# A change to a kernel

A Trainium2 kernel in Tile. Each change is traced through the code before it is run; then its result is given, and at the end why.

## The inputs

From the reference program:

~~~python
D_MODEL = 1024
BATCH = 1
SEQ = 512
DEPTH = 1
D_PLE = 256
HEAD_DIM = 64
ROPE_DIM = HEAD_DIM // 4
ROPE_THETA = 500000.0
N_HEADS_A = 8
N_HEADS_B = 8
WIDTH_A = N_HEADS_A * HEAD_DIM
WIDTH_B = N_HEADS_B * HEAD_DIM
N_IDX_HEADS = 8
IDX_DIM = 64
TOPK_MAX = 256
Q_BLOCK = 128
EPS = 1e-6
NEG = -1e30
SPLITS = (WIDTH_A, HEAD_DIM, HEAD_DIM, WIDTH_A,
          N_IDX_HEADS * IDX_DIM, IDX_DIM, N_IDX_HEADS,
          WIDTH_B, WIDTH_B, WIDTH_B, N_HEADS_B, WIDTH_B)
D_IN = sum(SPLITS)
ROPE_THETA_2 = 10000.0
BLOCK = 128
SWA_HEADS = 8
SWA_KV_HEADS = 2
SWA_GROUP = SWA_HEADS // SWA_KV_HEADS
WINDOW = 128
MLA_HEADS = 8
MLA_NOPE_DIM = 64
MLA_ROPE_DIM = 32
MLA_V_DIM = 64
MLA_QK_DIM = MLA_NOPE_DIM + MLA_ROPE_DIM
Q_LORA_RANK = 384
KV_LORA_RANK = 256
D_FF = -(-8 * D_MODEL // (3 * 256)) * 256
IN_WIDTH = int(sum(IN_SIZES))
IN_OFFSETS = [int(v) for v in np.cumsum(IN_SIZES)[:-1]]
_drawn_inputs = setup_inputs
def setup_inputs(seed=0):
    out = dict(first_inputs(seed))
    for name, value in second_inputs(seed + 1).items():
        if name != "x":
            out[name + "_2"] = value
    return out
def setup_inputs(seed=0):
    import zlib
    import numpy as np
    out = dict(_drawn_inputs(seed))
    spreads = {}
    factors = {'g_post': 4.427,
     'g_ple': 4.707,
     'mix_norm_g_2': 8.0,
     'swa_sinks_2': 182.463,
     'q_norm_g_2': 8.0,
     'kv_norm_g_2': 8.0,
     'ffn_norm_g_2': 5.708,
     'final_norm_g_2': 23.931}
    for name, (base, spread) in spreads.items():
        noise = np.random.default_rng([zlib.crc32(name.encode()), seed]).standard_normal(out[name].shape)
        drawn = base * np.exp(spread * noise) if base else spread * noise
        out[name] = __import__('jax').numpy.asarray(drawn.astype(out[name].dtype))
    for name, factor in factors.items():
        out[name] = (out[name] * factor).astype(out[name].dtype)
    return out
~~~

## The kernel

This version passes the check below. Parts that the changes do not touch are left out, as marked.

~~~python
import itertools
from contextlib import ExitStack
import numpy as np
import concourse.bass as bass
import concourse.tile as tile
from concourse import mybir
from concourse._compat import with_exitstack
from concourse.masks import make_identity
F32 = mybir.dt.float32
FR = mybir.dt.float32r
AF = mybir.ActivationFunctionType
OP = mybir.AluOpType
PSUM = bass.MemoryType.PSUM
S = 512
D = 1024
NB = 4
# ... lines 17 to 29 left out
):
    nc = tc.nc
    pool = ctx.enter_context(tc.tile_pool(name="sb", bufs=1))
    psum = ctx.enter_context(tc.tile_pool(name="ps", bufs=1, space=PSUM))
    def unit(name, tag, shape=None, dt=FR):
        return pool.tile(shape or [128, 8, 512], dt, name=name, tag=tag)
# ... lines 36 to 40 left out
        return pool.tile([128, 512], F32, name="att", tag="att", bufs=1)
# ... lines 42 to 45 left out
    def t_bank(name="T"):
        return psum.tile([128, 4, 128], F32, name=name, tag="T", bufs=2)
    def s_bank(name="S"):
        return psum.tile([128, 512], F32, name=name, tag="S", bufs=2)
    def av_bank(name="AV"):
        return psum.tile([128, 512], F32, name=name, tag="AV", bufs=1)
    def blk(i):
        return slice(i * 128, (i + 1) * 128)
    NORM = "pool"
# ... lines 55 to 64 stand in the diff
    nc.gpsimd.memset(causal, 0.0)
    nc.gpsimd.affine_select(out=causal[:, 384:], in_=causal[:, 384:], pattern=[[-1, 128]],
# ... lines 67 to 69 left out
    ropes = {0: pool.tile([128, NB, 16], F32, name="rope0", tag="rope")}
    xs = unit("xs", "U3", [128, NB, 1024], F32)
# ... lines 72 to 76 left out
    specs = {
# ... lines 78 to 100 left out
        "q2": ([(w_in_2, 0, 512, 0)], 8),
        "kv2": ([(w_in_2, 512, 256, 0)], 8),
        "ql": ([(w_in_2, 768, 384, 0)], 8),
        "kvl": ([(w_in_2, 1152, 288, 0)], 8),
        "ga0": ([(w_in_2, 1440, 512, 0)], 8),
# ... lines 106 to 117 stand in the diff
        "o21": ([(w_out_2, 512, 512, 0)], 8),
    }
# ... lines 120 to 124 left out
        specs[f"dn{i}"] = ([(w_down_2, 512 * i, 512, 0)], 22)
    stream, first_of = [], {}
# ... lines 127 to 142 stand in the diff
        while len(ws) <= min(i, len(stream) - 1):
# ... lines 144 to 169 stand in the diff
        elif order == "head":
            blocks = [list(range(min(2, ng)))] + [[g] for g in range(2, ng)]
# ... lines 172 to 175 left out
        ps = {}
        for bi, b in enumerate(blocks):
# ... lines 178 to 180 left out
            for si, (t, n0, nn) in enumerate(subs):
                if t not in ps:
                    ps[t] = s_bank("mm") if t == 3 and order != "all" else mm_bank()
                for g in b:
                    k0, nk = ks[g]
                    convert_to(f0 + g)
                    wh, wl = ws[f0 + g]
                    for j in range(nk):
                        kc = k0 + j
                        ah, al = act(kc)
                        first, last = kc == 0, kc == nkc - 1
                        if tok:
                            o = ps[t][:, :ncols]
                            seq = [(ah[:, blk(t)], wh[:, j, :ncols]), (ah[:, blk(t)], wl[:, j, :ncols]),
                                   (al[:, blk(t)], wh[:, j, :ncols])]
                        else:
                            c = slice(t * 128, (t + 1) * 128)
                            o = ps[t][:, n0:n0 + nn]
                            seq = [(wh[:, j, c], ah[:, n0:n0 + nn]), (wh[:, j, c], al[:, n0:n0 + nn]),
                                   (wl[:, j, c], ah[:, n0:n0 + nn])]
                        for i, (x_, m) in enumerate(seq):
                            nc.tensor.matmul(o, x_, m, start=first and i == 0 and n0 == 0, stop=last and i == 2)
# ... lines 203 to 240 stand in the diff
        if scale is None:
            nc.scalar.copy(hi, src)
            nc.vector.tensor_sub(lo, src, hi.bitcast(F32))
        else:
            nc.scalar.activation(hi, src, AF.Copy, scale=scale)
            nc.vector.scalar_tensor_tensor(lo, src, scale, hi.bitcast(F32), op0=OP.mult, op1=OP.subtract)
# ... lines 247 to 252 left out
    def to_T(src, n, hh, hl, tb):
        for c in range(0, n, 4):
            m = min(4, n - c)
            T = t_bank()
            for i in range(m):
                nc.tensor.transpose(T[:, i, :], src[:, blk(c + i)], ident)
            split(hh[:, c:c + m, blk(tb)], hl[:, c:c + m, blk(tb)], T[:, :m, :])
# ... lines 260 to 264 left out
        nc.vector.scalar_tensor_tensor(xn, xt, r, gb, op0=OP.mult, op1=OP.mult)
        to_T(xn, 8, hh, hl, tb)
    def rope_into(dst, src, c0, half, tb, heads, tmp=None):
        rope = ropes[0 if c0 == 0 else 1]
        c = c0 if c0 == 0 else c0 - 16
        cos = rope[:, tb, c:c + half][:, None, :].to_broadcast([128, heads, half])
        sin = rope[:, tb, c + half:c + 2 * half][:, None, :].to_broadcast([128, heads, half])
        n = heads * half
        t = p2("ropet", [128, 512]) if tmp is None else tmp
        a = [t[:, i * n:(i + 1) * n].rearrange("p (h d) -> p h d", d=half) for i in range(2)]
        nc.vector.tensor_mul(a[0], src[:, :, half:2 * half], sin)
        nc.vector.tensor_mul(a[1], src[:, :, 0:half], sin)
        nc.vector.tensor_mul(dst[:, :, 0:half], src[:, :, 0:half], cos)
        nc.vector.tensor_mul(dst[:, :, half:2 * half], src[:, :, half:2 * half], cos)
        nc.vector.tensor_sub(dst[:, :, 0:half], dst[:, :, 0:half], a[0])
        nc.vector.tensor_add(dst[:, :, half:2 * half], dst[:, :, half:2 * half], a[1])
    def q_stack(qs, T, tb, scale=None):
# ... lines 282 to 291 left out
    def softmax_step(Sb, n, mask, sink=None, cq=None):
        P = p2("P")
        nm = small("nm")
        mark[0] = nc.vector.tensor_tensor_reduce(P[:, :n], Sb[:, :n], mask, op0=OP.add, op1=OP.min, scale=1.0,
                                                 scalar=3e38 if sink is None else sink[0], accum_out=nm).ins
# ... lines 297 to 312 left out
        return P
    class Step:
# ... lines 315 to 330 stand in the diff
            self.P[qb] = softmax_step(Sb, n, mask_of(qb), **soft(qb))
        def do_turn(self, qb, keys, groups, pt_tiles):
            g = groups(qb)
            if g not in self.pt:
                self.pt[g] = pt_tiles(g)
            ph, pl, place = self.pt[g]
            P = self.P.pop(qb)
            T = t_bank()
# ... lines 339 to 342 left out
        def do_values(self, qb, groups, value_plan):
# ... lines 344 to 348 left out
            ph, pl, _ = self.pt.pop(g)
# ... lines 350 to 357 left out
    class Pair:
        def __init__(self, then):
            self.then, self.att = then, None
        def head_done(self, AV, o):
            if o == 0:
                self.att = att_tile()
            att = self.att
            a, b = (slice(0, 64), slice(64, 128)) if o == 0 else (slice(64, 128), slice(0, 64))
            nc.scalar.copy(att[a, :], AV[b, :])
            nc.vector.tensor_add(att[a, :], AV[a, :], att[a, :])
            if o == 1:
                self.then(att)
    def causal_tiles(g):
        if g == 0:
            ph = pool.tile([128, 2, 256], FR, name="ph0", tag="ph0", bufs=1)
            pl = pool.tile([128, 2, 256], FR, name="pl0", tag="pl0", bufs=1)
        else:
            ph, pl = q4("ph", [128, 4, 256], FR), q4("pl", [128, 4, 256], FR)
        return ph, pl, lambda qb, T: [(lambda t: t[:, :qb + 1, blk(qb % 2)], T[:, :qb + 1, :])]
# ... lines 377 to 386 stand in the diff
            k0 = max(0, qb - 1)
            return [(lambda t, kb=kb: t[:, kb, blk(qb - kb)], T[:, kb - k0, :]) for kb in range(k0, qb + 1)]
        return ph, pl, place
    def window_head(h, qk, v, pair, mask_of, sink):
        return Head(h, qk, v, pair, mask_of, lambda qb: {"sink": sink},
                    lambda qb: range(max(0, qb - 1), qb + 1), lambda qb: 0, window_tiles,
                    lambda g: [(kb, kb * 128, slice(0, 256 if kb < 3 else 128)) for kb in (0, 2, 1, 3)]).steps
    def v_split(V, src):
        nc.scalar.copy(V[:, :, 0, :], src)
        nc.vector.tensor_sub(V[:, :, 1, :], src, V[:, :, 0, :].bitcast(F32))
    def silu_gate(dst, ps):
        th = p2("th")
        nc.scalar.activation(th, ps, AF.Tanh, scale=0.5)
        nc.vector.scalar_tensor_tensor(dst, th, 1.0, ps, op0=OP.add, op1=OP.mult)
    hh, hl = unit("hh", "U0"), unit("hl", "U1")
    for tb in range(NB):
        nc.sync.dma_start(xs[:, tb, :], xv[:, tb, :])
        if tb == 0:
            gb = g_bcast(g_pre)
        convert_to(tb)
# ... lines 407 to 413 stand in the diff
    bfb = pool.tile([128, 8], F32, name="bfb", tag="bfb")
    nc.sync.dma_start(bfb, bass.AP(tensor=b_forget.tensor, offset=b_forget.offset, ap=[[0, 128], [1, 8]]))
    def ev_misc(tb, ps):
        t = p2("misc")
        nc.scalar.copy(t[:, :208], ps)
        kk = t[:, 0:128].rearrange("p (h d) -> p h d", d=64)
        st = t[:, 256:512].rearrange("p (h a d) -> p h a d", h=2, a=2)
        nc.gpsimd.tensor_copy(st[:, :, 0, 16:], kk[:, :, 16:])
        rope_into(st[:, :, 0, :], kk, 0, 8, tb, 2, t[:, 208:240])
        nc.vector.tensor_copy(st[:, :, 1, :], st[:, :, 0, :])
# ... lines 424 to 430 stand in the diff
        nc.gpsimd.tensor_add(fz[:, tb, :], t[:, 200:208], bfb)
    qi = unit("qi", "U2")
    def ev_rope_q(qs, scale):
        def f(tb, ps):
            st = p2("qst")
            s3 = st.rearrange("p (h d) -> p h d", d=64)
            p3 = ps.rearrange("p (h d) -> p h d", d=64)
            nc.scalar.copy(s3[:, :, 16:], p3[:, :, 16:])
            rope_into(s3, p3, 0, 8, tb, 8)
            T = t_bank()
            for i in range(4):
                nc.tensor.transpose(T[:, i, :], st[:, blk(i)], ident)
            q_stack(qs, T, tb, scale)
# ... lines 444 to 446 left out
    qb_ = unit("qb", "U3")
# ... lines 448 to 472 left out
    for tb in range(NB):
# ... lines 474 to 481 left out
    T = t_bank()
    for tb in range(NB):
        nc.tensor.transpose(T[:16, tb, :], chl[:, tb * 8:tb * 8 + 8, :].bitcast(F32).rearrange("p h s -> p (h s)"),
                            ident)
    ct = pool.tile([16, 512], FR, name="ct", tag="ct")
    nc.scalar.copy(ct, T[:16].rearrange("p a b -> p (a b)"))
# ... lines 488 to 492 left out
                            base=1, channel_multiplier=-1)
# ... lines 494 to 507 stand in the diff
    def ev_gate(au):
        def f(c, ps):
            th = p2("th")
            nc.scalar.activation(th, ps, AF.Tanh, scale=0.5)
            nc.vector.scalar_tensor_tensor(au[:, 4 + c, :], th, 1.0, ps, op0=OP.add, op1=OP.mult)
# ... lines 513 to 527 stand in the diff
            nc.vector.scalar_tensor_tensor(sc, rl[:, :n], wi[:, qb, h:h + 1], causal[:, 512 - n:],
                                           op0=OP.mult, op1=OP.subtract)
        else:
# ... lines 531 to 538 stand in the diff
        for r in range(TOPK // 8):
# ... lines 540 to 545 left out
            side.append(rnd)
    run(product("vb", H, ev_vb, True, "all"), TOPK_EVERY)
    run(product("gate_b", H, ev_gate(ab), False), TOPK_EVERY)
    def fox_qk(h):
        def f(Sb, qb, k0, n):
# ... lines 551 to 557 stand in the diff
        nc.vector.scalar_tensor_tensor(att, att, 0.5, au[:, 4 + pi, :].bitcast(F32), op0=OP.mult, op1=OP.mult)
        split(au[:, pi, :], au[:, 4 + pi, :], att)
    def ev_tanh(dst, g):
        def f(c, ps):
            nc.scalar.activation(dst[:, 4 * g + c, :], ps, AF.Tanh, scale=0.5)
        return f
    ta = unit("ta", "U2", dt=F32)
    steps = []
    for pi in range(4):
        pair = Pair(lambda att, pi=pi: half_gated(att, ab, pi))
# ... lines 568 to 575 stand in the diff
    run(product("gate_a", H, ev_gate(aa), False), 2)
    while side:
        side.pop(0)()
    acc = unit("acc", "U5", dt=F32)
    def ev_yb(g):
        def f(c, ps):
            d = acc[:, 4 * g + c, :]
            nc.vector.scalar_tensor_tensor(d, d, 1.0, ps, op0=OP.add, op1=OP.mult)
        return f
    AB = lambda kc: (ab[:, kc, :], ab[:, 4 + kc, :])
    steps = []
    for pi in range(4):
# ... lines 588 to 599 stand in the diff
            i = 4 * g + c
            t = p2("ya")
            nc.vector.scalar_tensor_tensor(t, ta[:, i, :], 1.0, ps, op0=OP.add, op1=OP.mult)
            nc.vector.tensor_add(t, t, acc[:, i, :])
            split(mh[:, i, :], ml[:, i, :], t, 0.5)
        return f
    for g in range(2):
        run(product(f"ya{g}", lambda kc: (aa[:, kc, :], aa[:, 4 + kc, :]), ev_ya(g), False))
    ob = unit("ob", "U2", [128, NB, 1024], F32)
    xr = unit("xr", "U5", [128, NB, 1024], F32)
    for tb in range(NB):
# ... lines 611 to 616 left out
    def rstd2(ss, n, f=1.0):
        v = small("var")
        nc.gpsimd.tensor_scalar(v, ss[:, 0:1], 1.0 / n, EPS / (f * f), op0=OP.mult, op1=OP.add)
        nc.gpsimd.tensor_scalar(v, ss[:, 1:2], 1.0 / n, v, op0=OP.mult, op1=OP.add)
        r = small("rstd")
        nc.gpsimd.tensor_tensor(r, v, mhalf, op=OP.pow)
# ... lines 623 to 631 stand in the diff
            nc.vector.tensor_mul(ob[:, tb, 512 * nh:512 * nh + 512], ps, gb[:, 512 * nh:512 * nh + 512])
            sum_sq(ps, ssq[:, tb, nh:nh + 1])
            if nh == 1:
                nc.vector.scalar_tensor_tensor(xr[:, tb, :], ob[:, tb, :], rstd2(ssq[:, tb, :], D), xr[:, tb, :],
                                               op0=OP.mult, op1=OP.add)
                to_T(xr[:, tb, :], 8, x2h, x2l, tb)
        return f
    run(product("out0", pair_act(mh, ml), ev_out(0), True))
    run(product("out1", pair_act(mh, ml), ev_out(1), True, "tail"))
    eb = unit("eb", "U4", [128, NB, 1024], F32)
    def ev_e(nh):
        def f(tb, ps):
# ... lines 644 to 650 stand in the diff
    gple, gmix = gs[:, 0, :], gs[:, 1, :]
    h2h, h2l = unit("h2h", "U3"), unit("h2l", "U6")
    ssg = pool.tile([128, NB, 2], F32, name="ssg", tag="ssg")
    x3d = tc.dram_tile([S, D], F32, name="x3d")
    x3v = x3d.rearrange("(b p) d -> p b d", p=128)
    def ev_pg(nh):
# ... lines 657 to 675 left out
    H2 = pair_act(h2h, h2l)
    ropes[1] = pool.tile([128, NB, 96], F32, name="rope1", tag="ct")
    nc.sync.dma_start(ropes[1], rope_tab[:, 16:112].rearrange("(b p) c -> p b c", p=128))
    bk = pool.tile([128, 384], F32, name="bk", tag="va")
    band = bk[:, :256]
    kr = bk[:, 256:].rearrange("p (b d) -> p b d", d=32)
    nc.gpsimd.memset(band, 0.0)
    nc.gpsimd.affine_select(out=band[:, :128], in_=band[:, :128], pattern=[[1, 128]],
                            compare_op=OP.is_ge, fill=BIG, base=-1, channel_multiplier=-1)
# ... lines 685 to 692 stand in the diff
    nc.vector.tensor_scalar(sk[:, 1, :], sk[:, 0, :], -1.0, None, op0=OP.mult)
    def ev_q2(tb, ps):
        st = p2("qst")
        rope_into(st.rearrange("p (h d) -> p h d", d=64), ps.rearrange("p (h d) -> p h d", d=64), 16, 32, tb, 8)
        T = t_bank()
        for i in range(4):
            nc.tensor.transpose(T[:, i, :], st[:, blk(i)], ident)
        q_stack(q2, T, tb, -0.125)
    def ev_kv2(tb, ps):
        st = p2("kst", [128, 2, 2, 64])
        rope_into(st[:, :, 0, :], ps[:, 0:128].rearrange("p (h d) -> p h d", d=64), 16, 32, tb, 2)
        nc.vector.tensor_copy(st[:, :, 1, :], st[:, :, 0, :])
# ... lines 705 to 712 stand in the diff
    for t, g, n in ((gq, q_norm_g_2, 384), (gkv, kv_norm_g_2, 256)):
        nc.sync.dma_start(t[:, :n], bass.AP(tensor=g.tensor, offset=g.offset, ap=[[0, 128], [1, n]]))
    cq = unit("cq", "U4")
    ckl = pool.tile([128, 2, 512], FR, name="ckl", tag="idx")
    def lat_norm(ps, n, g, hh_, hl_, tb):
        st = p2("lat")
        ss = small("ss")
        nc.scalar.activation(st[:, :n], ps, AF.Square, accum_out=ss)
        r = rstd(ss, n)
        nc.vector.scalar_tensor_tensor(st[:, :n], ps, r, g, op0=OP.mult, op1=OP.mult)
        to_T(st, n // 128, hh_, hl_, tb)
    def ev_ql(tb, ps):
        lat_norm(ps, 384, gq[:, :384], cq[:, 0:3], cq[:, 3:6], tb)
    def ev_kvl(tb, ps):
        lat_norm(ps[:, :256], 256, gkv[:, :256], cq[:, 6:8], ckl, tb)
        rope_into(kr[:, tb:tb + 1, :], ps[:, 256:288].rearrange("p (h d) -> p h d", h=1), 80, 16, tb, 1)
# ... lines 729 to 806 stand in the diff
            i = 4 * g + c
            t = p2("ym")
            nc.vector.scalar_tensor_tensor(t, tb2[:, i, :], 1.0, ps, op0=OP.add, op1=OP.mult)
            nc.vector.tensor_add(t, t, ta2[:, i, :])
            split(yh[:, i, :], yl[:, i, :], t, 0.5)
# ... lines 812 to 815 left out
    for tb in range(NB):
# ... lines 817 to 820 left out
        def f(tb, ps):
            xx = x4[:, tb, 512 * nh:512 * nh + 512]
            nc.vector.tensor_add(xx, xx, ps)
            if nh == 1:
                norm_T(x4[:, tb, :], gffn, h3h, h3l, tb)
        return f
    run(product("o20", pair_act(yh, yl), ev_o2(0), True))
    run(product("o21", pair_act(yh, yl), ev_o2(1), True, "all"))
# ... lines 829 to 832 left out
    places = ["U5", "U2", "U4", "U6"]
# ... lines 834 to 843 stand in the diff
            f4 = [q4("fa4", [128, 2, 512], FR) for _ in range(2)]
            f4.append(pool.tile([128, 2, 512], FR, name="fa4", tag="idx"))
            f4 = [(t[:, 0, :], t[:, 1, :]) for t in f4] + [(p2("fa4", dt=FR), p2("fa4", dt=FR))]
        def place(i):
            if i < 16:
# ... lines 849 to 857 stand in the diff
        run(product(f"fg{gi}", H3, ev_g, False, "head" if gi == 0 else "mid", n, gi == 0))
        run(product(f"fu{gi}", H3, ev_u, False, "mid", n))
    gfin = None
    ssf = pool.tile([128, NB], F32, name="ssf", tag="ssf")
    ov = out.rearrange("(b p) d -> p b d", p=128)
    gfin = unit("gfin", "U0", [128, 4, 1024], F32)
# ... lines 864 to 866 left out
        def f(tb, ps):
            xx = x4[:, tb, 512 * nh:512 * nh + 512]
            nc.vector.tensor_add(xx, xx, ps)
            if nh == 1:
                o = gfin[:, 1 + tb % 3, :]
                nc.scalar.activation(o, x4[:, tb, :], AF.Square, accum_out=ssf[:, tb:tb + 1])
                r = rstd(ssf[:, tb:tb + 1], D)
                nc.vector.scalar_tensor_tensor(o, x4[:, tb, :], r, gfin[:, 0, :], op0=OP.mult, op1=OP.mult)
                nc.sync.dma_start(ov[:, tb, :], o)
        return f
    for nh in range(2):
# ... lines 878 to 898 left out
    for fr in (fa, f64, f32_):
# ... lines 900 to 902 left out
def kernel(**inputs):
# ... lines 904 to 907 left out
    for name in _INS:
        a = np.ascontiguousarray(np.asarray(inputs[name]).reshape(_SHAPES[name]))
        arrays[f"in_{name}_dram"] = a
        args.append(nc.dram_tensor(f"in_{name}_dram", a.shape, mybir.dt.from_np(a.dtype), kind="ExternalInput").ap())
    tab = _rope_tables()
    arrays["rope_tab_dram"] = tab
    args.append(nc.dram_tensor("rope_tab_dram", tab.shape, F32, kind="ExternalInput").ap())
    args.append(nc.dram_tensor("out_0_dram", (S, D), F32, kind="ExternalOutput").ap())
# ... lines 916 to 919 left out
~~~

## The check

Each version is built for the chip and then run in the instruction-level simulator with its race detector on. The run must end, and the outputs must be finite and agree with the reference within bounds. A version can fail by a data race, a semaphore race, a deadlock, NaN or inf, wrong values, a read of memory that it has not written, or a refusal by the build. The simulator fills memory that was never written with NaN and refuses most reads of bytes that still belong to an earlier tile. Tile gives a tile its slot at its first write; tiles of one tag take their slots in the order in which the code first writes them, while other ready work may be reordered; a deadlock over slots is found when the kernel is built.

## Change 1, to the kernel above

~~~diff
--- before.py
+++ after.py
@@ -55,10 +55,14 @@
     TOPK_EVERY = 3
     FOX_EVERY = 3
     Q2O = "all"
+    IDX = (1.5, 2, 2, 0.5)
+    LATE = 3
     FOX = (2.0, 2, 2, 1.0)
     DSA = (2.75, 2, 2, 0.5)
-    SWA = (4.1, 3, 2, 0.5)
-    MLA = (0.85, 3, 2, 0.3)
+    SWN = 26
+    SWA = (4.9, 3, 2, 0.5)
+    SWB = (1.6, 3, 2, 0.5)
+    MLA = (1.8, 3, 2, 0.3)
     ident = pool.tile([128, 128], F32, name="ident", tag="ident")
     make_identity(nc, ident)
     causal = pool.tile([128, 512], F32, name="causal", tag="causal")
@@ -106,12 +110,18 @@
         "ga1": ([(w_in_2, 1952, 512, 0)], 8),
         "gb0": ([(w_in_2, 2464, 512, 0)], 8),
         "gb1": ([(w_in_2, 2976, 512, 0)], 8),
-        "uq0": ([(w_uq_2, 0, 384, 0)], 3),
-        "ukv0": ([(w_ukv_2, 0, 512, 0)], 2),
-        "os0": ([(w_o_swa_2, 0, 512, 0)], 4),
-        "ukv1": ([(w_ukv_2, 512, 512, 0)], 2),
-        "uq1": ([(w_uq_2, 384, 384, 0)], 3),
-        "os1": ([(w_o_swa_2, 512, 512, 0)], 4),
+        "uq0": ([(w_uq_2, 0, 192, 0)], 3),
+        "ukv0": ([(w_ukv_2, 0, 256, 0)], 2),
+        "uq1": ([(w_uq_2, 192, 192, 0)], 3),
+        "ukv1": ([(w_ukv_2, 256, 256, 0)], 2),
+        "os0": ([(w_o_swa_2, 0, 256, 0)], 4),
+        "uq2": ([(w_uq_2, 384, 192, 0)], 3),
+        "ukv2": ([(w_ukv_2, 512, 256, 0)], 2),
+        "os1": ([(w_o_swa_2, 256, 256, 0)], 4),
+        "uq3": ([(w_uq_2, 576, 192, 0)], 3),
+        "ukv3": ([(w_ukv_2, 768, 256, 0)], 2),
+        "os2": ([(w_o_swa_2, 512, 256, 0)], 4),
+        "os3": ([(w_o_swa_2, 768, 256, 0)], 4),
         "om0": ([(w_o_mla_2, 0, 512, 0)], 4),
         "om1": ([(w_o_mla_2, 512, 512, 0)], 4),
         "o20": ([(w_out_2, 0, 512, 0)], 8),
@@ -127,16 +137,19 @@
     for name, (pieces, nkc) in specs.items():
         first_of[name] = len(stream)
         ncols = sum(q[2] for q in pieces)
-        stream += [(pieces, k, min(2, nkc - k), ncols) for k in range(0, nkc, 2)]
+        step = 1024 // ncols
+        stream += [(pieces, k, min(step, nkc - k), ncols) for k in range(0, nkc, step)]
     raws, ws = [], []
     fine = [False]
+    spent, upto = set(), [0]
     def load_to(i):
         while len(raws) <= min(i, len(stream) - 1):
             pieces, k0, nk, ncols = stream[len(raws)]
-            raw = pool.tile([128, 2, 512], F32, name="raw", tag="raw", bufs=2)
+            raw = pool.tile([128, 1024], F32, name="raw", tag="raw", bufs=2)
+            raw = raw[:, :nk * ncols].rearrange("p (k c) -> p k c", c=ncols)
             for w, c0, n, at in pieces:
                 nc.sync.dma_start(
-                    raw[:, :nk, at:at + n],
+                    raw[:, :, at:at + n],
                     w[k0 * 128:(k0 + nk) * 128, c0:c0 + n].rearrange("(k p) c -> p k c", p=128))
             raws.append(raw)
     def convert_to(i):
@@ -144,26 +157,36 @@
             load_to(len(ws))
             pieces, k0, nk, ncols = stream[len(ws)]
             raw = raws[len(ws)]
-            hi = pool.tile([128, 2, 512], FR, name="wh", tag="wh", bufs=4)
-            lo = pool.tile([128, 2, 512], FR, name="wl", tag="wl", bufs=4)
-            for js in ([slice(j, j + 1) for j in range(nk)] if fine[0] else [slice(0, nk)]):
-                nc.scalar.copy(hi[:, js, :ncols], raw[:, js, :ncols])
-                mark[0] = nc.vector.tensor_sub(lo[:, js, :ncols], raw[:, js, :ncols],
-                                               hi[:, js, :ncols].bitcast(F32)).ins
+            hi, lo = [pool.tile([128, 1024], FR, name=t, tag=t, bufs=4)[:, :nk * ncols].rearrange(
+                "p (k c) -> p k c", c=ncols) for t in ("wh", "wl")]
+            cut = (nk + 1) // 2 if fine[0] else nk
+            for js in [slice(j, min(nk, j + cut)) for j in range(0, nk, cut)]:
+                nc.scalar.copy(hi[:, js], raw[:, js])
+                mark[0] = nc.vector.tensor_sub(lo[:, js], raw[:, js], hi[:, js].bitcast(F32)).ins
             ws.append((hi, lo))
     def used(i):
-        convert_to(i + 4)
-        load_to(i + 6)
+        spent.add(i)
+        while upto[0] in spent:
+            upto[0] += 1
+        convert_to(upto[0] + 3)
+        load_to(upto[0] + 5)
     side = []
     mark = [None]
     def side_task():
         with tc.issue_after(mark[0]):
             side.pop(0)()
+    late, done = [], set()
+    def tick(n=1):
+        for e in late:
+            e[0] -= n
+        while late and late[0][0] <= 0:
+            late.pop(0)[1]()
     def product(name, act, evac, tok, order="mid", parts=4, halves=False):
         pieces, nkc = specs[name]
         ncols = sum(q[2] for q in pieces)
         f0 = first_of[name]
-        ks = [(k, min(2, nkc - k)) for k in range(0, nkc, 2)]
+        step = 1024 // ncols
+        ks = [(k, min(step, nkc - k)) for k in range(0, nkc, step)]
         ng = len(ks)
         if order == "mid":
             blocks = [[g] for g in range(ng)]
@@ -203,38 +226,67 @@
                         if si == len(subs) - 1 and j == nk - 1:
                             used(f0 + g)
                         if last and nn == S:
-                            evac(t, ps[t][:, :ncols] if tok else ps[t])
-                        yield
+                            rest = evac(t, ps[t][:, :ncols] if tok else ps[t])
+                            if rest:
+                                late.append([LATE, rest])
+                        yield ncols / 512 if tok else nn / 512
+                        tick(ncols / 512 if tok else nn / 512)
+        late.append([late[-1][0] if late else 0, lambda: done.add(name)])
+        tick(0)
     def run(gen, every=0):
         for i, _ in enumerate(gen):
             if every and side and i % every == every - 1:
                 side_task()
+        tick(LATE)
+    def weave(a, b):
+        owed = {a: 0.0, b: 0.0}
+        while owed:
+            for g in sorted(owed, key=owed.get):
+                c = next(g, None)
+                if c is None:
+                    del owed[g]
+                    break
+                if c:
+                    owed[g] += c
+                    yield c
+                    break
+            else:
+                yield 0
     def taker(*gens):
         g = itertools.chain(*gens)
         owed = [0.0]
         def take(n):
             owed[0] += n
-            while owed[0] >= 1:
-                owed[0] -= 1
-                if next(g, g) is g:
+            while owed[0] > 0:
+                c = next(g, None)
+                if not c:
+                    tick(LATE)
                     owed[0] = 0
+                else:
+                    owed[0] -= c
         return take
-    def interleave(steps, take, per, lag=2, vlag=2, fr=0.5, every=0):
+    def interleave(steps, take, every=0):
         fine[0] = True
+        end = max(t + p[1] + p[2] for t, (_, p) in enumerate(steps))
         with tc.manual_schedule(engines={mybir.EngineType.PE}):
-            for t in range(len(steps) + lag + vlag):
+            for t in range(end + 1):
+                per, _, _, fr = steps[min(t, len(steps) - 1)][1]
                 if t < len(steps):
-                    steps[t].scores()
+                    steps[t][0].scores(take)
                 take(per * fr)
-                if 0 <= t - lag - vlag < len(steps):
-                    steps[t - lag - vlag].values()
-                if 0 <= t - lag < len(steps):
-                    steps[t - lag].turn()
+                for u, (st, p) in enumerate(steps):
+                    if u + p[1] + p[2] == t:
+                        st.values()
+                for u, (st, p) in enumerate(steps):
+                    if u + p[1] == t:
+                        st.turn()
                 if every and side and t % every == every - 1:
                     side_task()
                 take(per * (1 - fr))
             take(1e9)
         fine[0] = False
+    def paced(steps, pace):
+        return [(st, pace) for st in steps]
     def pair_act(hh, hl):
         return lambda kc: (hh[:, kc, :], hl[:, kc, :])
     def split(hi, lo, src, scale=None):
@@ -315,16 +367,19 @@
         def __init__(self, scores, turn, values):
             self.scores, self.turn, self.values = scores, turn, values
     class Head:
-        def __init__(self, h, qk, v, pair, mask_of, soft, keys, groups, pt_tiles, value_plan):
+        def __init__(self, h, qk, v, pair, mask_of, soft, keys, groups, pt_tiles, value_plan, needs=frozenset()):
+            self.needs = needs
             self.h, self.qk, self.v, self.pair = h, qk, v, pair
             self.P, self.pt, self.av = {}, {}, None
             self.steps = []
             for qb in range(NB):
                 self.steps.append(Step(
-                    lambda qb=qb: self.do_scores(qb, keys(qb), mask_of, soft),
+                    lambda take, qb=qb: self.do_scores(take, qb, keys(qb), mask_of, soft),
                     lambda qb=qb: self.do_turn(qb, keys(qb), groups, pt_tiles),
                     lambda qb=qb: self.do_values(qb, groups, value_plan)))
-        def do_scores(self, qb, keys, mask_of, soft):
+        def do_scores(self, take, qb, keys, mask_of, soft):
+            while not self.needs <= done:
+                take(1)
             Sb = s_bank()
             n = len(keys) * 128
             self.qk(Sb, qb, keys[0] * 128, n)
@@ -377,10 +432,10 @@
     def causal_plan(g):
         return [(kb, g * 256 + (128 if kb == 2 * g + 1 else 0), slice(128 if kb == 2 * g + 1 else 0, 256))
                 for kb in range(2 * g + 2)]
-    def causal_head(h, qk, v, pair, mask_of=None, cq_of=None):
+    def causal_head(h, qk, v, pair, mask_of=None, cq_of=None, needs=frozenset()):
         return Head(h, qk, v, pair, mask_of or (lambda qb: causal[:, 384 - qb * 128:]),
                     (lambda qb: {"cq": cq_of(qb)}) if cq_of else (lambda qb: {}),
-                    lambda qb: range(qb + 1), lambda qb: qb // 2, causal_tiles, causal_plan).steps
+                    lambda qb: range(qb + 1), lambda qb: qb // 2, causal_tiles, causal_plan, needs).steps
     def window_tiles(g):
         ph, pl = q4("ph", [128, 4, 256], FR), q4("pl", [128, 4, 256], FR)
         def place(qb, T):
@@ -407,7 +462,7 @@
     for tb in range(NB):
         norm_T(xs[:, tb, :], gb, hh, hl, tb)
     H = pair_act(hh, hl)
-    kik = pool.tile([128, 4, 512], FR, name="kik", tag="V1")
+    kik = [pool.tile([128, 2, 512], FR, name="kik", tag=f"V{2 + i}") for i in range(2)]
     va = pool.tile([128, NB, 128], FR, name="va", tag="va")
     wi = pool.tile([128, NB, 8], F32, name="wi", tag="wi")
     fz = pool.tile([128, NB, 8], F32, name="fz", tag="fz")
@@ -424,7 +479,8 @@
         T = t_bank()
         for i in range(2):
             nc.tensor.transpose(T[:, i, :], st[:, i].rearrange("p a d -> p (a d)"), ident)
-        split(kik[:, 0::2, blk(tb)], kik[:, 1::2, blk(tb)], T[:, :2, :])
+        for i in range(2):
+            split(kik[i][:, 0, blk(tb)], kik[i][:, 1, blk(tb)], T[:, i, :])
         nc.scalar.copy(va[:, tb, 0:64], t[:, 128:192])
         nc.gpsimd.tensor_sub(va[:, tb, 64:128], t[:, 128:192], va[:, tb, 0:64].bitcast(F32))
         nc.scalar.activation(wi[:, tb, :], t[:, 192:200], AF.Copy, scale=8.0 ** -0.5 * 64.0 ** -0.5)
@@ -494,14 +550,14 @@
     sel = pool.tile([16, 8], FR, name="sel", tag="sel")
     nc.vector.tensor_copy(sel, self_)
     kb_ = unit("kb", "U4")
-    kbl = pool.tile([128, 4, 512], FR, name="kbl", tag="V0")
+    kbl = [pool.tile([128, 2, 512], FR, name="kbl", tag=f"V{i}") for i in range(2)]
     vb = unit("vb", "U5", [128, NB, 8, 2, 64])
     ab = unit("ab", "U6")
     def ev_kb(c, ps):
         for o in range(2):
             a, b = (slice(0, 64), slice(64, 128)) if o == 0 else (slice(64, 128), slice(0, 64))
             nc.scalar.copy(kb_[a, 2 * c + o, :], ps[a, :])
-            nc.vector.tensor_sub(kbl[a, c, :], ps[a, :], kb_[a, 2 * c + o, :].bitcast(F32))
+            nc.vector.tensor_sub(kbl[c // 2][a, c % 2, :], ps[a, :], kb_[a, 2 * c + o, :].bitcast(F32))
             nc.scalar.copy(kb_[b, 2 * c + o, :], ps[a, :])
     def ev_vb(tb, ps):
         v_split(vb[:, tb], ps.rearrange("p (h d) -> p h d", d=64))
@@ -513,15 +569,15 @@
         return f
     mk = pool.tile([128, 1152], F32, name="mk", tag="idx")
     moff = {1: 0, 2: 256, 3: 640}
-    def qk_shared(qs, kt, i, h, Sb, qb, k0, n):
+    def qk_shared(qs, kt, h, Sb, qb, k0, n):
         b = 64 * (h % 2)
-        nc.tensor.matmul(Sb[:, :n], qs[:, h, blk(qb)], kt[:, i, k0:k0 + n], start=True, stop=False)
-        nc.tensor.matmul(Sb[:, :n], qs[b:b + 64, h, blk(qb)], kt[b:b + 64, i + 1, k0:k0 + n], start=False, stop=True)
+        nc.tensor.matmul(Sb[:, :n], qs[:, h, blk(qb)], kt[:, 0, k0:k0 + n], start=True, stop=False)
+        nc.tensor.matmul(Sb[:, :n], qs[b:b + 64, h, blk(qb)], kt[b:b + 64, 1, k0:k0 + n], start=False, stop=True)
     def index_step(qb, h):
         n = (qb + 1) * 128
         sc = mk[:, moff[qb]:moff[qb] + n]
         Sb = s_bank()
-        qk_shared(qi, kik, 0, h, Sb, qb, 0, n)
+        qk_shared(qi, kik[0], h, Sb, qb, 0, n)
         rl = p2("rl")
         nc.scalar.activation(rl[:, :n], Sb[:, :n], AF.Relu)
         if h == 0:
@@ -531,8 +587,9 @@
             nc.vector.scalar_tensor_tensor(sc, rl[:, :n], wi[:, qb, h:h + 1], sc, op0=OP.mult, op1=OP.add)
     def nothing():
         pass
-    interleave([Step(lambda qb=qb, h=h: index_step(qb, h), nothing, nothing) for qb in range(1, NB) for h in range(8)],
-               taker(product("kb", H, ev_kb, False, "all")), 1.5)
+    interleave(paced([Step(lambda take, qb=qb, h=h: index_step(qb, h), nothing, nothing)
+                      for qb in range(1, NB) for h in range(8)], IDX),
+               taker(product("kb", H, ev_kb, False, "all")))
     for qb in range(1, NB):
         n = (qb + 1) * 128
         sc = mk[:, moff[qb]:moff[qb] + n]
@@ -551,7 +608,7 @@
             b = 64 * (h % 2)
             o = Sb[:, :n]
             nc.tensor.matmul(o, qb_[:, h, blk(qb)], kb_[:, h, :n], start=True, stop=False)
-            nc.tensor.matmul(o, qb_[b:b + 64, h, blk(qb)], kbl[b:b + 64, h // 2, :n], start=False, stop=False)
+            nc.tensor.matmul(o, qb_[b:b + 64, h, blk(qb)], kbl[h // 4][b:b + 64, h // 2 % 2, :n], start=False, stop=False)
             nc.tensor.matmul(o, sel[:, h:h + 1].to_broadcast([16, 128]), ct[:, :n], start=False, stop=True)
         return f
     def half_gated(att, au, pi):
@@ -568,8 +625,8 @@
         for h in (2 * pi, 2 * pi + 1):
             steps += causal_head(h, fox_qk(h), lambda kb, h=h: vb[:, kb, h].rearrange("p a d -> p (a d)"), pair,
                                  cq_of=lambda qb, h=h: ctok[:, qb * 8 + h:qb * 8 + h + 1])
-    interleave(steps, taker(product("ma0", H, ev_tanh(ta, 0), False, "all"),
-                            product("ma1", H, ev_tanh(ta, 1), False, "all")), *FOX, FOX_EVERY)
+    interleave(paced(steps, FOX), taker(product("ma0", H, ev_tanh(ta, 0), False, "all"),
+                                        product("ma1", H, ev_tanh(ta, 1), False, "all")), FOX_EVERY)
     qa = unit("qa", "U3")
     run(product("qa", H, ev_rope_q(qa, -0.125), True), 2)
     aa = unit("aa", "U4")
@@ -588,12 +645,12 @@
         pair = Pair(lambda att, pi=pi: half_gated(att, aa, pi))
         for h in (2 * pi, 2 * pi + 1):
             steps += causal_head(
-                h, lambda Sb, qb, k0, n, h=h: qk_shared(qa, kik, 2, h, Sb, qb, k0, n), lambda kb: va[:, kb, :], pair,
+                h, lambda Sb, qb, k0, n, h=h: qk_shared(qa, kik[1], h, Sb, qb, k0, n), lambda kb: va[:, kb, :], pair,
                 mask_of=lambda qb: causal[:, 384:] if qb == 0 else mk[:, moff[qb]:moff[qb] + (qb + 1) * 128])
-    interleave(steps, taker(product("mb0", H, ev_tanh(acc, 0), False, "all"),
+    interleave(paced(steps, DSA), taker(product("mb0", H, ev_tanh(acc, 0), False, "all"),
                             product("mb1", H, ev_tanh(acc, 1), False, "all"),
                             product("yb0", AB, ev_yb(0), False, "all"),
-                            product("yb1", AB, ev_yb(1), False, "all")), *DSA)
+                            product("yb1", AB, ev_yb(1), False, "all")))
     mh, ml = unit("mh", "U3"), unit("ml", "U6")
     def ev_ya(g):
         def f(c, ps):
@@ -623,9 +680,9 @@
         return r
     pst = unit("pst", "U4", [128, NB, 256], F32)
     nc.sync.dma_start(pst, p.rearrange("(b p) d -> p b d", p=128))
-    pT = pool.tile([128, 4, 512], FR, name="pT", tag="V0")
+    pT = [pool.tile([128, 2, 512], FR, name="pT", tag=f"V{i}") for i in range(2)]
     for tb in range(NB):
-        to_T(pst[:, tb, :], 2, pT[:, 0:2], pT[:, 2:4], tb)
+        to_T(pst[:, tb, :], 2, pT[0], pT[1], tb)
     gb = g_bcast(g_post)
     def ev_out(nh):
         def f(tb, ps):
@@ -644,7 +701,7 @@
             nc.scalar.copy(eb[:, tb, 512 * nh:512 * nh + 512], ps)
         return f
     for nh in range(2):
-        run(product(f"e{nh}", lambda kc: (pT[:, kc, :], pT[:, 2 + kc, :]), ev_e(nh), True))
+        run(product(f"e{nh}", lambda kc: (pT[0][:, kc, :], pT[1][:, kc, :]), ev_e(nh), True))
     gs = unit("gs", "U2", [128, 4, 1024], F32)
     for i, g in enumerate((g_ple, mix_norm_g_2)):
         nc.sync.dma_start(gs[:, i, :], bass.AP(tensor=g.tensor, offset=g.offset, ap=[[0, 128], [1, 1024]]))
@@ -685,8 +742,8 @@
     nc.gpsimd.affine_select(out=band[:, 128:], in_=band[:, 128:], pattern=[[-1, 128]],
                             compare_op=OP.is_ge, fill=BIG, base=0, channel_multiplier=1)
     q2 = unit("q2", "U0")
-    k2 = pool.tile([128, 4, 512], FR, name="k2", tag="V0")
-    v2 = pool.tile([128, NB, 2, 2, 64], FR, name="v2", tag="V1")
+    k2 = [pool.tile([128, 2, 512], FR, name="k2", tag=f"V{i}") for i in range(2)]
+    v2 = [pool.tile([128, NB, 2, 64], FR, name="v2", tag=f"V{2 + i}") for i in range(2)]
     sk = pool.tile([128, 2, 8], F32, name="sk", tag="sk")
     nc.sync.dma_start(sk[:, 0, :], bass.AP(tensor=swa_sinks_2.tensor, offset=swa_sinks_2.offset,
                                            ap=[[0, 128], [1, 8]]))
@@ -705,8 +762,10 @@
         T = t_bank()
         for i in range(2):
             nc.tensor.transpose(T[:, i, :], st[:, i].rearrange("p a d -> p (a d)"), ident)
-        split(k2[:, 0::2, blk(tb)], k2[:, 1::2, blk(tb)], T[:, :2, :])
-        v_split(v2[:, tb], ps[:, 128:256].rearrange("p (h d) -> p h d", d=64))
+        for i in range(2):
+            split(k2[i][:, 0, blk(tb)], k2[i][:, 1, blk(tb)], T[:, i, :])
+            nc.scalar.copy(v2[i][:, tb, 0, :], ps[:, 128 + 64 * i:192 + 64 * i])
+            nc.vector.tensor_sub(v2[i][:, tb, 1, :], ps[:, 128 + 64 * i:192 + 64 * i], v2[i][:, tb, 0, :].bitcast(F32))
     run(product("q2", H2, ev_q2, True, Q2O))
     run(product("kv2", H2, ev_kv2, True))
     gq, gkv = p2("gq"), p2("gkv")
@@ -729,78 +788,87 @@
     run(product("ql", H2, ev_ql, True))
     run(product("kvl", H2, ev_kvl, True))
     as_ = unit("as", "U1")
+    as_done = []
     ta2, tb2 = unit("ta2", "U2", dt=F32), unit("tb2", "U5", dt=F32)
     def swa_qk(h):
         def f(Sb, qb, k0, n):
             kv, b = h // 4, 64 * (h % 2)
             ks = slice(k0, k0 + n)
-            nc.tensor.matmul(Sb[:, :n], q2[:, h, blk(qb)], k2[:, 2 * kv, ks], start=True, stop=False)
-            nc.tensor.matmul(Sb[:, :n], q2[b:b + 64, h, blk(qb)], k2[b:b + 64, 2 * kv + 1, ks], start=False, stop=True)
+            nc.tensor.matmul(Sb[:, :n], q2[:, h, blk(qb)], k2[kv][:, 0, ks], start=True, stop=False)
+            nc.tensor.matmul(Sb[:, :n], q2[b:b + 64, h, blk(qb)], k2[kv][b:b + 64, 1, ks], start=False, stop=True)
         return f
     steps = []
     for pi in range(4):
-        pair = Pair(lambda att, pi=pi: split(as_[:, pi, :], as_[:, 4 + pi, :], att))
+        pair = Pair(lambda att, pi=pi: (split(as_[:, pi, :], as_[:, 4 + pi, :], att), as_done.append(pi)))
         for h in (2 * pi, 2 * pi + 1):
-            steps += window_head(h, swa_qk(h), lambda kb, h=h: v2[:, kb, h // 4].rearrange("p a d -> p (a d)"), pair,
+            steps += window_head(h, swa_qk(h), lambda kb, h=h: v2[h // 4][:, kb].rearrange("p a d -> p (a d)"), pair,
                                  lambda qb: band if qb else band[:, 128:], (sk[:, 1, h:h + 1], sk[:, 0, h:h + 1]))
-    interleave(steps, taker(*[product(f"ga{g}", H2, ev_tanh(ta2, g), False, "all") for g in range(2)],
-                            *[product(f"gb{g}", H2, ev_tanh(tb2, g), False, "all") for g in range(2)]), *SWA)
-    am = unit("am", "U0")
     SC = -(96.0 ** -0.5)
-    qm, km, vm = {}, {}, {}
-    def mla_q(hf):
-        qm[hf] = unit(f"qm{hf}", "U3")
-        def f(tb, ps):
+    am, qm, km, vm = [], [], [], {}
+    def heads_T(st, dst, pi, tb, scale):
+        def f():
+            T = t_bank()
+            for i in range(2):
+                nc.tensor.transpose(T[:96, i, :], st[:, 96 * i:96 * i + 96], ident)
+            d = dst[0][:96, pi % 2]
+            split(d[:, 0:2, blk(tb)], d[:, 2:4, blk(tb)], T[:96, :2], scale)
+        return f
+    def mla_qkv(pi):
+        if not qm:
+            qm.append(pool.tile([128, 2, 4, 512], FR, name="qm", tag="U3"))
+            km.append(pool.tile([128, 2, 4, 512], FR, name="km", tag="U6"))
+        vm[pi] = pool.tile([128, NB, 2, 2, 64], FR, name="vm", tag=f"V{(0, 2, 1, 3)[pi]}")
+        def ev_uq(tb, ps):
             st = p2("qst")
-            s3 = st[:, :384].rearrange("p (h d) -> p h d", d=96)
+            s3 = st[:, :192].rearrange("p (h d) -> p h d", d=96)
             p3 = ps.rearrange("p (h d) -> p h d", d=96)
             nc.scalar.copy(s3[:, :, :64], p3[:, :, :64])
-            rope_into(s3[:, :, 64:], p3[:, :, 64:], 80, 16, tb, 4)
-            T = t_bank()
-            for i in range(4):
-                nc.tensor.transpose(T[:96, i, :], s3[:, i, :], ident)
-            split(qm[hf][:96, 0:4, blk(tb)], qm[hf][:96, 4:8, blk(tb)], T[:96], SC)
-        run(product(f"uq{hf}", lambda kc: (cq[:, kc, :], cq[:, 3 + kc, :]), f, True))
-    def mla_kv(hf):
-        km[hf] = unit(f"km{hf}", "U6")
-        vm[hf] = pool.tile([128, NB, 4, 2, 64], FR, name=f"vm{hf}", tag=f"V{hf}")
-        def f(tb, ps):
+            rope_into(s3[:, :, 64:], p3[:, :, 64:], 80, 16, tb, 2, st[:, 192:256])
+            return heads_T(st, qm, pi, tb, SC)
+        def ev_ukv(tb, ps):
             p3 = ps.rearrange("p (h d) -> p h d", d=128)
             st = p2("qst")
-            s3 = st[:, :384].rearrange("p (h d) -> p h d", d=96)
+            s3 = st[:, :192].rearrange("p (h d) -> p h d", d=96)
             nc.scalar.copy(s3[:, :, :64], p3[:, :, :64])
-            nc.gpsimd.tensor_copy(s3[:, :, 64:], kr[:, tb, None, :].to_broadcast([128, 4, 32]))
-            v_split(vm[hf][:, tb], p3[:, :, 64:])
-            T = t_bank()
-            for i in range(4):
-                nc.tensor.transpose(T[:96, i, :], s3[:, i, :], ident)
-            split(km[hf][:96, 0:4, blk(tb)], km[hf][:96, 4:8, blk(tb)], T[:96])
-        run(product(f"ukv{hf}", lambda kc: (cq[:, 6 + kc, :], ckl[:, kc, :]), f, True))
-    def mla_att(hf, take):
-        steps = []
-        for pi in range(2):
-            c = 2 * hf + pi
-            pair = Pair(lambda att, c=c: split(am[:, c, :], am[:, 4 + c, :], att))
-            for i in (2 * pi, 2 * pi + 1):
-                def qk(Sb, qb, k0, n, i=i):
-                    q, k, o = qm[hf], km[hf], Sb[:, :n]
-                    nc.tensor.matmul(o, q[:96, i, blk(qb)], k[:96, i, :n], start=True, stop=False)
-                    nc.tensor.matmul(o, q[:96, i, blk(qb)], k[:96, 4 + i, :n], start=False, stop=False)
-                    nc.tensor.matmul(o, q[:96, 4 + i, blk(qb)], k[:96, i, :n], start=False, stop=True)
-                steps += causal_head(i, qk, lambda kb, i=i: vm[hf][:, kb, i].rearrange("p a d -> p (a d)"), pair)
-        interleave(steps, take, *MLA)
+            nc.gpsimd.tensor_copy(s3[:, :, 64:], kr[:, tb, None, :].to_broadcast([128, 2, 32]))
+            v_split(vm[pi][:, tb], p3[:, :, 64:])
+            return heads_T(st, km, pi, tb, None)
+        yield from product(f"uq{pi}", lambda kc: (cq[:, kc, :], cq[:, 3 + kc, :]), ev_uq, True, "all")
+        yield from product(f"ukv{pi}", lambda kc: (cq[:, 6 + kc, :], ckl[:, kc, :]), ev_ukv, True, "all")
+    def am_split(pi):
+        def f(att):
+            if not am:
+                am.append(unit("am", "U0"))
+            split(am[0][:, pi, :], am[0][:, 4 + pi, :], att)
+        return f
+    def mla_qk(pi, i):
+        def f(Sb, qb, k0, n):
+            q, k, o = qm[0][:96, pi % 2], km[0][:96, pi % 2], Sb[:, :n]
+            nc.tensor.matmul(o, q[:, i, blk(qb)], k[:, i, :n], start=True, stop=False)
+            nc.tensor.matmul(o, q[:, i, blk(qb)], k[:, 2 + i, :n], start=False, stop=False)
+            nc.tensor.matmul(o, q[:, 2 + i, blk(qb)], k[:, i, :n], start=False, stop=True)
+        return f
     def ev_ys(g):
         def f(c, ps):
-            d = ta2[:, 4 * g + c, :]
+            d = ta2[:, 2 * g + c, :]
             nc.vector.scalar_tensor_tensor(d, d, 1.0, ps, op0=OP.add, op1=OP.mult)
         return f
-    AS = lambda kc: (as_[:, kc, :], as_[:, 4 + kc, :])
-    mla_q(0)
-    mla_kv(0)
-    mla_att(0, taker(product("os0", AS, ev_ys(0), False, "all")))
-    mla_kv(1)
-    mla_q(1)
-    mla_att(1, taker(product("os1", AS, ev_ys(1), False, "all")))
+    def swa_out(g):
+        while len(as_done) < 4:
+            yield 0
+        yield from product(f"os{g}", lambda kc: (as_[:, kc, :], as_[:, 4 + kc, :]), ev_ys(g), False, "all", 2)
+    steps = paced(steps[:SWN], SWA) + paced(steps[SWN:], SWB)
+    for pi in range(4):
+        pair = Pair(am_split(pi))
+        for i in range(2):
+            steps += paced(causal_head(
+                i, mla_qk(pi, i), lambda kb, pi=pi, i=i: vm[pi][:, kb, i].rearrange("p a d -> p (a d)"), pair,
+                needs={f"uq{pi}", f"ukv{pi}"}), MLA)
+    interleave(steps, taker(*[product(f"ga{g}", H2, ev_tanh(ta2, g), False, "all") for g in range(2)],
+                            *[product(f"gb{g}", H2, ev_tanh(tb2, g), False, "all") for g in range(2)],
+                            mla_qkv(0), weave(mla_qkv(1), swa_out(0)), weave(mla_qkv(2), swa_out(1)),
+                            weave(mla_qkv(3), swa_out(2)), swa_out(3)))
+    am = am[0]
     yh, yl = unit("yh", "U4"), unit("yl", "U6")
     def ev_ym(g):
         def f(c, ps):
@@ -834,10 +902,10 @@
     groups = [(0, 4), (4, 4), (8, 4), (12, 4), (16, 4), (20, 2)]
     for gi, (c0, n) in enumerate(groups):
         if gi == 5:
-            f5 = pool.tile([128, 4, 512], FR, name="fa5", tag="V0")
-        ag = pool.tile([128, 4, 512], F32, name="ag", tag="V1")
+            f5 = [pool.tile([128, 2, 512], FR, name="fa5", tag=f"V{i}") for i in range(2)]
+        ag = [pool.tile([128, 2, 512], F32, name="ag", tag=f"V{2 + i}") for i in range(2)]
         def ev_g(c, ps, ag=ag):
-            silu_gate(ag[:, c, :], ps)
+            silu_gate(ag[c // 2][:, c % 2, :], ps)
         if gi < 4:
             fa[gi] = unit(f"fa{gi}", places[gi])
         elif gi == 4:
@@ -849,9 +917,9 @@
                 return chunk(i)
             if i < 20:
                 return f4[i - 16]
-            return f5[:, i - 20, :], f5[:, 2 + i - 20, :]
+            return f5[0][:, i - 20, :], f5[1][:, i - 20, :]
         def ev_u(c, ps, ag=ag, c0=c0):
-            t = ag[:, c, :]
+            t = ag[c // 2][:, c % 2, :]
             nc.vector.scalar_tensor_tensor(t, ps, 0.5, t, op0=OP.mult, op1=OP.mult)
             hi, lo = place(c0 + c)
             split(hi, lo, t)
~~~

### Trace

**Step 1. The hunks, in order.**
- Constants: `IDX`, `LATE`, `SWN`, `SWB` are new; `SWA` and `MLA` change pace.
- `specs`: `uq`/`ukv`/`os` become four slices each (192, 256, 256 columns).
- Stream: `step = 1024 // ncols`; `raw`, `wh`, `wl` become flat 1024-element tiles; `used` tracks `spent`/`upto`.
- `late`, `done`, `tick`; `product` yields costs and may defer a `rest`.
- `weave`, `taker`, `interleave`, `paced`; `Head` gains `needs`.
- Tags V0, V1 (8 KiB each) become V0..V3 (4 KiB each): `kik`, `kbl`, `pT`, `k2`, `v2`, `vm`, `f5`, `ag`.
- SWA and MLA merge into one `interleave`; `qm` (U3) and `km` (U6) hold two pairs; `am` takes U0 lazily.

**Step 2. Weight chunks.** Does every chunk fit 1024 elements? `uq`: step 5, nk 3, 576. `ukv`: step 4, nk 2, 512. `os`: 4x256 = 1024. `kvl`: step 3, chunks of 3, 3, 2, at most 864. The width-208 product: step 4, 832. `product` computes the same `step`, so `f0 + g` matches the stream. The DMA fills `raw[:, :, at:at + n]` for all k of the chunk, and `cut = (nk + 1) // 2` covers all k (nk 3: 0:2, 2:3; nk 1: 0:1). Nothing unwritten is read.

**Step 3. Four `wh` slots with weaving.** Can a fifth be demanded? `used` converts up to `upto[0] + 3`, and everything below `upto` is spent, so at most four are live. In the first weave the stream has uq1, ukv1, os0, then uq2, one chunk each: live indices u..u+3. `convert_to(f0 + g)` for os0 asks only u+2. Later weaves use uq2, ukv2, os1 and uq3, ukv3, os2, again contiguous. If os0 finishes before ukv1, `upto` simply stays. For one product in sequence, `used(i)` gives i+4 and i+6 as before. Closed by `convert_to(upto[0] + 3)`.

**Step 4. V tags.** Sizes: `vm` is 4x2x2x64x4 bytes = 4 KiB, `v2` 2 KiB, `ag` and `f5` 4 KiB. Four tags of 4 KiB equal the former two of 8 KiB. Early owners: `kbl` V0/V1 and `kik` V2/V3, then `pT` V0/V1, then `k2` V0/V1 and `v2` V2/V3. Split indices agree: head h of kbl reads `kbl[h // 4][..., h // 2 % 2]`, written at `kbl[c // 2][a, c % 2]` with c = h // 2. `ag[1]` in group 5 is never written and never read, as c is 0 or 1.

**Step 5. Pace of the merged loop.** The four gate products cost 32 each (8 kc x 4 chunks), 128 in all. Steps 0..25 give 26 x 4.9 = 127.4; steps 26..31 add 9.6, reaching 137. uq0 costs 12 x 0.375 = 4.5 and ukv0 8 x 0.5 = 4, so pair 0 ends at 136.5. Its last `rest` waits 3 more cost, so step 32 enters `while not self.needs <= done: take(1)` and pulls about 3. Each call adds 1 to `owed`, so work proceeds.

**Step 6. Can that loop spin for ever?** Needs are met by `done.add` entries in `late`. If the generator yields 0 or is exhausted, `take` runs `tick(LATE)`, which brings every entry to at most 0. At step 32 the weave's `swa_out(0)` yields 0, but `weave` then goes on to `mla_qkv(1)`, which yields nonzero. For pair 1 at step 40, `as_done` is full since step 36 (31+3+2). No build-time spin follows.

**Step 7. Do V-slot owners end in time?** `vm[0]` on V0 follows `k2[0]`, read by heads 0..3, steps 0..15; first written near step 29. `vm[1]` on V2 follows `v2[0]`, last read at step 20. `vm[2]` on V1 follows `k2[1]`, read to step 31; ukv2 starts only after the first weave, beyond step 40. `vm[3]` on V3 follows `v2[1]`, read to step 36, and is written later still. In traced PE order each old reader precedes the new writer, so no slot cycle arises.

**Step 8. U tags.** `qm` and `km` take U3 and U6 from `h2h`/`h2l`, whose last readers are the gb1 matmuls, exhausted earlier in the chain. `am` takes U0 from `q2`, read to step 31; `am_split` first fires about step 44. `cq` in U4 is read through ukv3; `yh` comes after the loop.

**Step 9. Is half `pi % 2` overwritten before its readers?** uq2 writes half 0; pair 0 reads it in scores of steps 32..39. `swa_out(0)` cannot begin before step 36's values, and its cost 8 takes over four steps at 1.8, so uq2 begins near step 40 or 41, or inside step 40's forced pulls. Its first `rest` comes 1.125 + 3 cost later. All pair 0 scores are already traced, so Tile records a WAR dependence and the values are right. uq3 against pair 1 (steps 40..47): the second weave costs 16.5 and begins around 40 or 41; natural pace reaches its end near step 50. Step 48's forced pulls may run into uq3, but step 47 is traced. Closed by the step order.

**Step 10. New operands.** The transpose `st[:, 96 * i:96 * i + 96]` is [128, 96] into `T[:96, i, :]`, and `d[:, 0:2, blk(tb)]` is [96, 2, 128], matching `T[:96, :2]`. The three `mla_qk` products use hi 0:2 and lo 2:4 consistently. The rope scratch `st[:, 192:256]` is 2 x 32 columns, outside `s3`. The GpSimd copy reads `kr` in SBUF only, legal under the Trainium skill's PSUM page.

**Step 11. Gate and output order.** `ev_ys` uses `2 * g + c`, g 0..3 and c 0..1: eight chunks, each written by `ev_tanh` before. `ev_ys` reads PSUM once and `ta2` once, which is legal. All `as_` parts exist by `len(as_done) < 4`.

**Step 12. Deferred tiles.** `st` stays live for about 3 cost beside the P tiles, four of them at lag 3. Could the `p2` slots run out in a cycle? About three `st` may be pending. The slot count and the mm bank count are in left-out lines, so this stays open; a P waiting on an older turn is freed by PE work traced in the same step, and pending `rest` work needs a T bank and, where it first writes `qm` or `km`, the U3 or U6 slot. Two woven products hold one mm bank each, evacuated at once.

**Step 13. Window to causal handover.** Head 7's `ph`/`pl` end at step 36; the first causal q4 pair arrives at step 37. `ph0` is first used at step 35, and its next use (4k+7) follows its values (4k+6). No overlap.

**Step 14. Forecast.** No fault was found in the printed lines. The riskiest access is uq2's write into `qm` half 0, closed by `swa_out` waiting for `as_done` and by the pull sitting after step 39's scores. The remaining doubt is a slot deadlock in `p2`. A pass is expected.

Verdict before the run: it passes the check (chance of passing: 77 in 100).

### Result

The version passed the check.

## Why change 1 passed

A near version read memory that it had not written, or went out of bounds:

~~~text
RuntimeError: Attempt to read data for sbuf tensor as_5921 (id: 947) accessed memory that's potentially conflicting with
  - x2l_4232 (line 35, id: 711)
~~~

From that version to this one (the hunks that bear on the fault; 5 others are left out):

~~~diff
--- before.py
+++ after.py
@@ -230,4 +239,18 @@
                 side_task()
         tick(LATE)
+    def weave(a, b):
+        owed = {a: 0.0, b: 0.0}
+        while owed:
+            for g in sorted(owed, key=owed.get):
+                c = next(g, None)
+                if c is None:
+                    del owed[g]
+                    break
+                if c:
+                    owed[g] += c
+                    yield c
+                    break
+            else:
+                yield 0
     def taker(*gens):
         g = itertools.chain(*gens)
@@ -237,5 +260,5 @@
             while owed[0] > 0:
                 c = next(g, None)
-                if c is None:
+                if not c:
                     tick(LATE)
                     owed[0] = 0
@@ -766,4 +789,5 @@
     run(product("kvl", H2, ev_kvl, True))
     as_ = unit("as", "U1")
+    as_done = []
     ta2, tb2 = unit("ta2", "U2", dt=F32), unit("tb2", "U5", dt=F32)
     def swa_qk(h):
@@ -776,5 +800,5 @@
     steps = []
     for pi in range(4):
-        pair = Pair(lambda att, pi=pi: split(as_[:, pi, :], as_[:, 4 + pi, :], att))
+        pair = Pair(lambda att, pi=pi: (split(as_[:, pi, :], as_[:, 4 + pi, :], att), as_done.append(pi)))
         for h in (2 * pi, 2 * pi + 1):
             steps += window_head(h, swa_qk(h), lambda kb, h=h: v2[h // 4][:, kb].rearrange("p a d -> p (a d)"), pair,
@@ -831,6 +855,8 @@
         return f
     def swa_out(g):
-        return product(f"os{g}", lambda kc: (as_[:, kc, :], as_[:, 4 + kc, :]), ev_ys(g), False, "all", 2)
-    steps = paced(steps, SWA)
+        while len(as_done) < 4:
+            yield 0
+        yield from product(f"os{g}", lambda kc: (as_[:, kc, :], as_[:, 4 + kc, :]), ev_ys(g), False, "all", 2)
+    steps = paced(steps[:SWN], SWA) + paced(steps[SWN:], SWB)
     for pi in range(4):
         pair = Pair(am_split(pi))
@@ -841,6 +867,6 @@
     interleave(steps, taker(*[product(f"ga{g}", H2, ev_tanh(ta2, g), False, "all") for g in range(2)],
                             *[product(f"gb{g}", H2, ev_tanh(tb2, g), False, "all") for g in range(2)],
-                            mla_qkv(0), mla_qkv(1), swa_out(0), mla_qkv(2), swa_out(1), mla_qkv(3),
-                            swa_out(2), swa_out(3)))
+                            mla_qkv(0), weave(mla_qkv(1), swa_out(0)), weave(mla_qkv(2), swa_out(1)),
+                            weave(mla_qkv(3), swa_out(2)), swa_out(3)))
     am = am[0]
     yh, yl = unit("yh", "U4"), unit("yl", "U6")
~~~

The easiest break was the output product reading `as_`. `os0`..`os3` read `as_[:, kc, :]` and `as_[:, 4 + kc, :]` for kc 0..3, but pair 3 is split only when head 7's values run: step 31 + 3 + 2 = 36. Since `os0` now shares one `taker` with that attention, the order of two separate `interleave` calls no longer puts the reads last.

`while len(as_done) < 4: yield 0` does. `as_done.append(pi)` follows the `split` in the same lambda, so `os0`'s matmuls are traced after all four writes and Tile can order them. `weave` passes over a 0 to `mla_qkv(1)`, and `if not c` stops `take` from spinning.

The near version chained a plain `swa_out(0)` after `mla_qkv(1)`. The products before it cost 128 + 8.5 + 8.5 = 145; the near version's pace is not printed, but at this version's `SWA` of 4.9 a step `os0` starts in step 29 and reaches kc = 3 in step 30, before step 36. Its message fits: the read of `as_` met bytes still belonging to `x2l`. The message does not name the chunk; pair 3's is likely. The rule, refusing bytes of an earlier tile, comes from the stated check and the message.

On a chip. No chip run of this version is shown, and a pass in the simulator leaves that open.

The trace in hindsight. The forecast was right. Step 11 decided it: "All `as_` parts exist by `len(as_done) < 4`"; step 6 rightly dates this to step 36. Step 14 ranked `qm` half 0 as riskiest instead.

Step 9 is false in places. "inside step 40's forced pulls": `uq1` and `ukv1` are in `done` by about step 35, when `weave` yields 0 and `tick(LATE)` runs, so step 40 forces nothing. "1.125 + 3": the third yield's own tick counts and woven `os1` ticks too, so the first `rest` runs after 4.25 pulled cost, close to the stated sum but not by that reckoning. Its conclusion survives.

Step 12 rested on left-out slot counts; the pass settles that no slot deadlock or refused read occurred there.

To carry over. When a product that reads an attention result is moved into the stream of work interleaved with that attention, check that an explicit gate, not the pace, places its first read after the last write of every chunk.
